# A change to a kernel

A Trainium2 kernel in raw Bass. Each change is traced through the code before it is run; then its result is given, and at the end why.

## The inputs

From the reference program:

~~~python
D_MODEL = 1024
BATCH = 1
SEQ = 2048
DEPTH = 1
CHUNK = 64
Q_BLOCK = 128
MLA_HEADS = 8
MLA_NOPE = 64
MLA_ROPE = 32
MLA_V = 64
MLA_Q_RANK = 256
MLA_KV_RANK = 128
ROPE_THETA = 10000.0
D_MLA = MLA_HEADS * MLA_V
HG_HEADS = 4
HG_DK = 128
HG_DV = 128
D_HG = HG_HEADS * HG_DV
D_MIX = D_MLA + D_HG
IN_SIZES = (MLA_Q_RANK, MLA_KV_RANK, MLA_ROPE, HG_HEADS * HG_DK, HG_HEADS * HG_DV, HG_HEADS * HG_DK, HG_HEADS * HG_DV)
IN_COLS = sum(IN_SIZES)
N_GROUPS = 4
EXPERTS_PER_GROUP = 8
N_EXPERTS = N_GROUPS * EXPERTS_PER_GROUP
TOP_K = 2
D_EXPERT = 512
MOE_BLOCK = 128
RMS_EPS = 1e-6
LN_EPS = 1e-5
ALPHA = (2.0 * DEPTH) ** 0.25
BETA = (8.0 * DEPTH) ** -0.25
kernel_name = "hybrid_mla_hgrn2_hiermoe_deepnorm"
~~~

The reference program's inputs, by name, type and shape:

~~~text
x: float32 [1, 2048, 1024]
positions: int32 [1, 2048]
w_in: float32 [1, 1024, 2464]
q_norm_g: float32 [1, 256]
w_uq: float32 [1, 256, 768]
kv_norm_g: float32 [1, 128]
w_ukv: float32 [1, 128, 1024]
mla_out_g: float32 [1, 512]
hg_lb_logits: float32 [2, 512]
hg_norm_g: float32 [1, 128]
w_out: float32 [1, 1024, 1024]
ln1_g: float32 [1, 1024]
ln1_b: float32 [1, 1024]
w_router_group: float32 [1, 1024, 4]
b_router_group: float32 [1, 4]
w_router_expert: float32 [1, 1024, 32]
b_router_expert: float32 [1, 32]
w1: float32 [1, 32, 1024, 512]
w3: float32 [1, 32, 1024, 512]
w2: float32 [1, 32, 512, 1024]
ln2_g: float32 [1, 1024]
ln2_b: float32 [1, 1024]
~~~

## The kernel

This version passes the check below. Parts that the changes do not touch are left out, as marked.

~~~python
from contextlib import ExitStack
import numpy as np
import concourse.bass as bass
from concourse import mybir
F32 = mybir.dt.float32
I32 = mybir.dt.int32
U32 = mybir.dt.uint32
F32R = mybir.dt.float32r
ALU = mybir.AluOpType
ACT = mybir.ActivationFunctionType
AX = mybir.AxisListType.X
P = 128
SEQ, DM = 2048, 1024
KT = DM // P
Q_RANK, KV_RANK, ROPE = 256, 128, 32
NOPE, VD, HEADS = 64, 64, 8
HG, DK = 4, 128
D_HG = HG * DK
NG, EPG = 4, 8
NE = NG * EPG
DE = 512
NT = SEQ // P
# ... lines 23 to 29 left out
SPAN = 256
NS = SEQ // SPAN
C = 32
NC = SPAN // C
# ... lines 34 to 37 left out
R_EXPERT, R_GROUP, R_BLOCK = 0, NE, 2 * NE
# ... lines 39 to 43 left out
class Hold:
    def __init__(self, op, cell, sem):
        self.op, self.cell, self.sem = op, cell, sem
    def __call__(self, eng, before):
        eng.wait_ge(self.sem, before)
        if self.op == "memset":
            ins = eng.memset(self.cell[:, 0:1], 0.0)
# ... lines 51 to 56 stand in the diff
    s = np.arange(P)
    c["causal"] = ((s[:, None] <= s[None, :]) & (s[:, None] // C == s[None, :] // C)).astype(np.float32)
# ... lines 59 to 98 left out
def phase_0(nc, t, d):
    with ExitStack() as ctx:
        sb = lambda name, shape, dt=F32: ctx.enter_context(nc.sbuf_tensor(name, shape, dt))
        sem = lambda name: ctx.enter_context(nc.semaphore(name))
# ... lines 103 to 163 left out
                step(v.tensor_scalar(t["trig"][:], t["trig"][:], col(C_SIGN), None, ALU.mult))
# ... lines 165 to 171 stand in the diff
        xT = sb("xT", [P, KT, SPAN])
# ... lines 173 to 184 left out
        am = sb("am", [P, 2, HG, P])
# ... lines 186 to 191 stand in the diff
        crs = sb("crs", [P, 2, SPAN])
# ... lines 193 to 195 left out
        x_loaded = sem("x_loaded"); x_turned = sem("x_turned")
# ... lines 197 to 200 left out
        cum = sem("cum"); carry = sem("carry"); gsum_ready = sem("gsum_ready"); gf_ready = sem("gf_ready"); centred = sem("centred")
        ep_ready = sem("ep_ready"); en_ready = sem("en_ready"); scaled = sem("scaled"); init = sem("a_init")
        k_turned = sem("k_turned"); kt_ready = sem("kt_ready"); a_done = sem("a_done"); a_ready = sem("a_ready")
# ... lines 204 to 208 left out
        with nc.Block() as block:
            @block.sync
            def _(sp):
                sp.dma_start(xt[:], xd[0]).then_inc(x_loaded, 16)
                def span(m, last):
                    if not last:
                        sp.wait_ge(x_turned, m * 4 + 4)
# ... lines 216 to 222 stand in the diff
            @block.tensor
            def _(pe):
                def turn_x(m):
                    pe.wait_ge(x_loaded, m * 16 + 16)
# ... lines 227 to 239 left out
                def project_f(step):
                    h, part = divmod(step, 4)
# ... lines 242 to 253 left out
                def span(m, last):
# ... lines 255 to 289 left out
                    else:
# ... lines 291 to 297 stand in the diff
                                            start=(j == lo), stop=(j == hi - 1))
                    ins.then_inc(c_sum, 1)
                    pe.wait_ge(scaled, m * 3 + 3)
# ... lines 301 to 332 left out
                    for c in range(NC):
# ... lines 334 to 343 left out
                        if not last:
                            if c == 0:
                                pe.wait_ge(a_ready, m * 2 + 2)
                            for step in (2 * c, 2 * c + 1) if c < NC - 1 else range(2 * c, 16):
                                project_f(step)
                    pe.wait_ge(osq, m * 2 + 2)
# ... lines 350 to 356 stand in the diff
            def _(act):
                def xT_part(m):
                    for n in range(0, 4, 2):
                        act.wait_ge(x_turned, m * 4 + 1 + n)
# ... lines 361 to 388 stand in the diff
                        b = B[(2 + h) % 4][:, 0:SPAN]
# ... lines 390 to 396 stand in the diff
                        nc.scalar.square(csq[:, n, :], B[b][:, 0:SPAN]).then_inc(c_sq, 1)
# ... lines 398 to 400 left out
                    for i in range(2):
# ... lines 402 to 412 stand in the diff
                        o = OB[i][:].rearrange("p (h n) -> p h n", h=HG)
                        nc.scalar.copy(ot[:, :, i * P:(i + 1) * P], o).then_inc(o_ready, 1)
                        nc.scalar.square(en[:, :, i * P:(i + 1) * P], o).then_inc(osq, 1)
                    for n in range(2):
# ... lines 417 to 423 stand in the diff
            def _(pool):
                nc.gpsimd.memset(state[:, 1], 0.0).then_inc(init, 1)
                nc.gpsimd.memset(lmx[:, :, NC:NC + 1], 0.0).then_inc(init, 1)
            @block.vector
            def _(v):
# ... lines 429 to 434 left out
                def span(m, last):
# ... lines 436 to 438 left out
                    v.reciprocal(gate[:], gate[:]).then_inc(sig_f, 1)
# ... lines 440 to 453 stand in the diff
                    v.wait_ge(carry, m * 2 + 2)
# ... lines 455 to 462 stand in the diff
                    values(1)
# ... lines 464 to 513 left out
                    v.reciprocal(rs[:], rs[:]).then_inc(r_steps, 1)
                    v.wait_ge(r_steps, m * 3 + 1)
                    v.wait_ge(o_ready, m * 2 + 2)
                    v.scalar_tensor_tensor(ot[:], ot[:], t["ghg"][:, 0:1], rs[:], ALU.mult, ALU.mult).then_inc(r_steps, 1)
# ... lines 518 to 528 stand in the diff
FIRST_BANK = [sum(BANKS[:n]) for n in range(len(ITEMS) + 1)]
NI, NBK = len(ITEMS), FIRST_BANK[len(ITEMS)]
def phase_b(nc, t, d):
    with ExitStack() as ctx:
        sb = lambda name, shape, dt=F32: ctx.enter_context(nc.sbuf_tensor(name, shape, dt))
        sem = lambda name: ctx.enter_context(nc.semaphore(name))
        psum = lambda name, n=512: ctx.enter_context(nc.psum_tensor(name, [P, n], F32))
# ... lines 536 to 552 left out
        w_loaded = sem("w_loaded"); folded = sem("folded"); rope_copied = sem("rope_copied")
        prep = sem("prep"); prep_act = sem("prep_act"); prep_dve = sem("prep_dve")
        s_done = sem("s_done"); masked = sem("masked"); mx_part = sem("mx_part"); mx_all = sem("mx_all"); nmx_ready = sem("nmx_ready")
        exp_done = sem("exp_done"); t_done = sem("t_done"); t_dve = sem("t_dve"); t_act = sem("t_act")
        pv_done = sem("pv_done"); rs_ready = sem("rs_ready"); rin_ready = sem("rin_ready"); o_out = sem("o_out")
        wq_d = d["w_uq"].rearrange("g (k p) x c -> g p k x c", p=P)
        wkv_d = d["w_ukv"]
# ... lines 560 to 581 stand in the diff
            def _(pe):
                for c in range(4):
# ... lines 584 to 598 stand in the diff
                        elif kind == "q":
# ... lines 600 to 620 left out
                    def weigh(n, gr):
# ... lines 622 to 625 left out
                        pe.wait_ge(t_dve if u % 2 == 0 else t_act, g * (NBK // 2) + u // 2 + 1)
                        for i in range(min(4, q + 1 - 4 * gr)):
                            kt_ = 4 * gr + i
                            ins = pe.matmul(OB[n % 2][:, 0:VD], prT[:, n % 2, kt_, :], vp[:, kt_, x * VD:(x + 1) * VD],
# ... lines 630 to 638 stand in the diff
                            for j in range(BANKS[n]):
# ... lines 640 to 647 left out
                        for gr in range(4):
                            if gr < turns:
# ... lines 650 to 663 stand in the diff
                        if kind == "k":
                            ins = nc.scalar.copy(kT[0:64, x, c * 512:(c + 1) * 512], b[0:64, :])
# ... lines 666 to 670 left out
                    for n in range(NI + 1):
# ... lines 672 to 681 left out
                        if n >= 1:
                            m = n - 1
                            for gr in range(BANKS[m]):
                                u = FIRST_BANK[m] + gr
                                if u % 2 == 1:
                                    w = min(4, ITEMS[m][1] + 1 - 4 * gr)
                                    act.wait_ge(t_done, g * NBK + u + 1)
                                    if m >= 2:
# ... lines 690 to 699 stand in the diff
                            v.tensor_tensor(qT[64:128, x, c * 512:(c + 1) * 512], S[n % 4][64:128, :],
                                            t["trig"][64:128, c * 512:(c + 1) * 512], ALU.mult).then_inc(prep_dve, 1)
                    for n in range(NI + 2):
# ... lines 703 to 709 stand in the diff
                                v.wait_ge(s_done, g * NBK + u + 1)
# ... lines 711 to 729 left out
                        if n >= 2:
# ... lines 731 to 734 left out
                            v.wait_ge(rs_ready, g * NI + m + 1)
                            v.reciprocal(rin[:, m:m + 1], rsa[:, m:m + 1]).then_inc(rin_ready, 1)
                            v.wait_ge(pv_done, g * NI + m + 1)
# ... lines 738 to 758 stand in the diff
        sd = sb("sd", [P, 2])
        rstd = sb("rstd", [P, 2])
        hT = sb("hT", [P, 2, KT, P])
        A = [psum(f"cA{i}") for i in range(1)]
# ... lines 763 to 770 stand in the diff
        rT = d["rT"].rearrange("(h p) n -> p h n", p=P)
# ... lines 772 to 777 stand in the diff
                step(m, False, False)
            step(STEPS - 1, False, True)
        with nc.Block() as block:
# ... lines 781 to 791 stand in the diff
                        sp.wait_ge(h_ready, m * 2 + 1 + i)
                        sp.dma_start(hd[m, i], hp[:, i]).then_inc(stored[i], 16)
                with sp.Fori(0, STEPS - 1) as m:
                    step(m, False)
                step(STEPS - 1, True)
                for i in range(2):
                    sp.wait_ge(stored[i], 16 * STEPS)
# ... lines 799 to 816 stand in the diff
                    pe.wait_ge(hT_act, n)
                    for half in range(2):
                        for k in range(4):
                            ins = pe.transpose(H[half][:, k * P:(k + 1) * P], hp[:, i, (4 * half + k) * P:(4 * half + k + 1) * P], t["ident"][:])
                        ins.then_inc(h_turned, 1)
# ... lines 822 to 838 stand in the diff
                        route(m * 2 - 1, 1)
                    project(m, 1)
# ... lines 841 to 848 stand in the diff
                logits(NT - 2, 0)
                route(NT - 1, 1)
# ... lines 851 to 859 stand in the diff
                    nc.scalar.copy(hT[:, i, 4:8, :], H[1][:].rearrange("p (k n) -> p k n", k=4)).then_inc(hT_act, 1)
                def attention(m, first):
                    for i in range(2):
# ... lines 863 to 869 stand in the diff
                        act.wait_ge(a_rs, m)
                    nc.scalar.activation(ars[:], ass[:], ACT.Sqrt, scale=1.0 / 512, bias=t["cols"][:, C_REPS:C_REPS + 1]).then_inc(a_root, 1)
                    for i in range(2):
# ... lines 873 to 875 left out
                        nc.scalar.activation(an[:, i, :], ap[:, i, :], ACT.Copy, scale=ars[:, i:i + 1]).then_inc(a_norm, 1)
                def step(m, first, last):
                    for i in range(2):
# ... lines 879 to 885 stand in the diff
# ... lines 886 to 888 left out
# ... lines 889 to 896 stand in the diff
            def _(pool):
                with pool.Fori(0, STEPS) as m:
                    for i in range(2):
                        pool.wait_ge(h_steps, m * 4 + 2 * i + 2)
# ... lines 901 to 907 stand in the diff
                    v.tensor_copy(hT[:, i, 0:4, :], H[0][:].rearrange("p (k n) -> p k n", k=4)).then_inc(hT_dve, 1)
# ... lines 909 to 925 stand in the diff
                        v.wait_ge(mixed, m * 2 + 1 + i)
                        v.wait_ge(x_loaded, m * 16 + 16)
# ... lines 928 to 942 left out
                        v.tensor_scalar(hp[:, i], hp[:, i], mv[:, i, 0:1], rstd[:, i:i + 1], ALU.subtract, ALU.mult).then_inc(h_steps, 1)
                        v.wait_ge(h_steps, m * 4 + 2 * i + 1)
                        v.tensor_tensor(hp[:, i], hp[:, i], g1[:], ALU.mult).then_inc(h_steps, 1)
# ... lines 946 to 956 stand in the diff
                logged(NT - 1)
def phase_d(nc, t, d):
    with ExitStack() as ctx:
        sb = lambda name, shape, dt=F32: ctx.enter_context(nc.sbuf_tensor(name, shape, dt))
        sem = lambda name: ctx.enter_context(nc.semaphore(name))
        rows = sb("d_rows", [P, 2 * NE + P])
        before = sb("d_before", [P, P])
# ... lines 964 to 976 left out
        wt = ctx.enter_context(nc.psum_tensor("dW", [P, 512], F32))
# ... lines 978 to 984 stand in the diff
# ... lines 985 to 1044 left out
                pairs = lambda a, w: a.rearrange("p n k -> p (n k)").unsqueeze(2).broadcast_to([P, NT * 2, w])
                count = lambda w: rows[:, R_BLOCK:R_BLOCK + w].unsqueeze(1).broadcast_to([P, NT * 2, w])
# ... lines 1047 to 1055 left out
                step(v.tensor_scalar(t["last"][:], bend[:, NE - 1:NE], -1.0, None, ALU.add))
# ... lines 1057 to 1063 left out
                step(v.tensor_copy(packed[:], order[:, 3:]))
# ... lines 1065 to 1071 stand in the diff
                act.wait_ge(steps, at["gexp"])
                nc.scalar.activation(gexp[:], gexp[:], ACT.Exp).then_inc(exps, 1)
                act.wait_ge(steps, at["de"])
                nc.scalar.activation(ee[:], de[:], ACT.Exp).then_inc(exps, 1)
            @block.tensor
            def _(pe):
                pe.wait_ge(steps, at["both"])
                b = both[:].rearrange("p n e -> p (n e)")
                pe.matmul(wt[:], before[:], b, start=True, stop=True).then_inc(ranks, 1)
                pe.matmul(al[:], t["ones"][:], b, start=True, stop=True).then_inc(ranks, 1)
# ... lines 1082 to 1088 stand in the diff
                    sp.dma_start(dst[:], d[src]).then_inc(loaded, 16)
def phase_e(nc, t, d):
    with ExitStack() as ctx:
        sb = lambda name, shape, dt=F32: ctx.enter_context(nc.sbuf_tensor(name, shape, dt))
        sem = lambda name: ctx.enter_context(nc.semaphore(name))
        psum = lambda name, n=512: ctx.enter_context(nc.psum_tensor(name, [P, n], F32))
        class Weights:
# ... lines 1096 to 1103 left out
            def words(self, o):
                return self.raw[:, bass.ds((o & 1) * self.k, self.k)]
# ... lines 1106 to 1364 left out
def phase_f(nc, t, d):
    TS = 4
    with ExitStack() as ctx:
        sb = lambda name, shape, dt=F32: ctx.enter_context(nc.sbuf_tensor(name, shape, dt))
        sem = lambda name: ctx.enter_context(nc.semaphore(name))
        g2 = sb("g2", [P, DM]); b2 = sb("b2", [P, DM])
        idx = sb("fidx", [P, TS, 2], U32); gt = sb("fgt", [P, TS, 2])
        yg = sb("yg", [P, TS, 2, DM])
        hs = sb("fhs", [P, TS, DM])
        z = sb("fz", [P, TS, DM])
# ... lines 1375 to 1381 stand in the diff
        M = NT // TS
        def steps(eng, step):
# ... lines 1384 to 1387 left out
        is_first = lambda m: isinstance(m, int) and m == 0
        is_last = lambda m: isinstance(m, int) and m == M - 1
        with nc.Block() as block:
# ... lines 1391 to 1412 left out
            def _(pool):
                hold = Hold("add", t["cell"], held)
# ... lines 1415 to 1441 left out
            def _(act):
                def weigh(m, i):
                    act.wait_ge(gt_ready, m + 1)
                    act.wait_ge(got[i], m * 32 + 32)
                    nc.scalar.activation(yg[:, i, 0], yg[:, i, 0], ACT.Copy, scale=gt[:, i, 0:1]).then_inc(first, 1)
# ... lines 1447 to 1458 stand in the diff
                    for i in range(TS):
                        earlier = i >= 1 or not is_first(m)
# ... lines 1461 to 1473 left out
            def _(v):
                hold = Hold("memset", t["cell"], held_v)
# ... lines 1476 to 1479 left out
                def combine(m, i):
# ... lines 1481 to 1501 left out
                    hold(v, n)
                    v.bn_aggr(mv[:, i], st[:, i]).then_inc(aggr, 1)
# ... lines 1504 to 1514 stand in the diff
                def step(m):
# ... lines 1516 to 1528 left out
def build(nc, d):
    with ExitStack() as ctx:
        t = {}
        def keep(ctx, name, shape, dt=F32):
# ... lines 1533 to 1539 left out
        with ExitStack() as attn:
# ... lines 1541 to 1546 left out
            with ExitStack() as proj:
# ... lines 1548 to 1550 left out
                    keep(proj, name, [P, n])
# ... lines 1552 to 1558 stand in the diff
            phase_b(nc, t, d)
# ... lines 1560 to 1563 left out
        for name, shape, dt in (("gates", [P, NT, 2], F32), ("slots", [P, NT, 2], U32),
                                ("tok", [P, NBP], I32), ("bexp", [P, NBP], I32), ("ords", [P, NBP], I32),
                                ("last", [P, 1], I32), ("idle", [P, 1], I32)):
# ... lines 1567 to 1582 left out
    for name, shape, dt in SCRATCH:
# ... lines 1584 to 1588 left out
~~~

## The check

Each version is built for the chip and then run in the instruction-level simulator with its race detector on. The run must end, and the outputs must be finite and agree with the reference within bounds. A version can fail by a data race, a semaphore race, a deadlock, NaN or inf, wrong values, a read of memory that it has not written, or a refusal by the build. The simulator fills memory that was never written with NaN and refuses most reads of bytes that still belong to an earlier tile.

## Change 1, to the kernel above

~~~diff
--- before.py
+++ after.py
@@ -51,6 +51,9 @@
         else:
             ins = eng.tensor_tensor(self.cell[:, 3:4], self.cell[:, 4:5], self.cell[:, 4:5], ALU.add)
         ins.then_inc(self.sem, 1)
+def since(eng, sem, count):
+    if not isinstance(count, int) or count > 0:
+        eng.wait_ge(sem, count)
 def shape_constants():
     c = {}
     c["ident"] = np.eye(P, dtype=np.float32)
@@ -165,7 +168,10 @@
 def phase_a(nc, t, d):
     with ExitStack() as ctx:
         sb = lambda name, shape, dt=F32: ctx.enter_context(nc.sbuf_tensor(name, shape, dt))
-        sem = lambda name: ctx.enter_context(nc.semaphore(name))
+        sems = []
+        def sem(name):
+            sems.append(nc.alloc_semaphore(name))
+            return sems[-1]
         psum = lambda name: ctx.enter_context(nc.psum_tensor(name, [P, 512], F32))
         wi = t["wi"]
         xt = sb("xt", [P, 2, DM])
@@ -186,6 +192,7 @@
         state = sb("state", [P, 2, HG, P])
         lmx = sb("lmx", [P, HG, NC + 1])
         gsum = sb("gsum", [P, HG, NC])
+        gsum2 = sb("gsum2", [P, HG, NC])
         gf = sb("gf", [P, HG, NC])
         cqr = sb("cqr", [P, 3, SPAN])
         csq = sb("csq", [P, 3, SPAN])
@@ -216,7 +223,8 @@
                         sp.dma_start(xt[:], xd[m + 1]).then_inc(x_loaded, 16)
                     sp.wait_ge(r_steps, m * 3 + 3)
                     sp.dma_start(rT[:, :, bass.ds(m * SPAN, SPAN)], ot[:]).then_inc(stored, 16)
-                with sp.Fori(0, NS - 1) as m:
+                span(0, False)
+                with sp.Fori(1, NS - 1) as m:
                     span(m, False)
                 span(NS - 1, True)
                 sp.wait_ge(stored, 16 * NS)
@@ -291,7 +299,7 @@
                         pe.wait_ge(c_sq, m * 3 + 3)
                         pe.wait_ge(c_raw, m * 3 + 3)
                         pe.wait_ge(kr_ready, m + 1)
-                    pe.wait_ge(o_root, m * 2)
+                    since(pe, o_root, m * 2)
                     for n, (lo, hi) in enumerate(((1, 3), (0, 1))):
                         for j in range(lo, hi):
                             ins = pe.matmul(UB[0][:, n * SPAN:(n + 1) * SPAN], t["ones"][:], csq[:, j, :],
@@ -350,7 +358,8 @@
                     pe.wait_ge(state_ready, m * NC + NC)
                     for n in range(2):
                         pe.matmul(UB[n][:], t["ones"][:], en[:, 2 * n:2 * n + 2, :], start=True, stop=True).then_inc(o_sum, 1)
-                with pe.Fori(0, NS - 1) as m:
+                span(0, False)
+                with pe.Fori(1, NS - 1) as m:
                     span(m, False)
                 span(NS - 1, True)
             @block.scalar
@@ -361,28 +370,28 @@
                         nc.scalar.copy(xT[:, 2 * n:2 * n + 2, :], B[(2 + n) % 4][:].rearrange("p (k n) -> p k n", k=2)).then_inc(xT_act, 1)
                 xT_part(0)
                 def span(m, last):
-                    act.wait_ge(scaled, m * 3)
-                    act.wait_ge(key_ready, m * 4)
-                    act.wait_ge(logf_ready, m * 4)
+                    since(act, scaled, m * 3)
+                    since(act, key_ready, m * 4)
+                    since(act, logf_ready, m * 4)
                     for h in range(HG):
                         act.wait_ge(projected, m * 18 + 2 + h // 2 * 2)
                         nc.scalar.activation(gate[:, h, :], B[2 + h // 2][:, h % 2 * SPAN:(h % 2 + 1) * SPAN], ACT.Exp, scale=-1.0).then_inc(f_exp, 1)
                     act.wait_ge(sig_f, m * 2 + 2)
-                    act.wait_ge(r_steps, m * 3)
+                    since(act, r_steps, m * 3)
                     for h in range(HG):
                         nc.scalar.activation(logf[:, h, :], gate[:, h, :], ACT.Ln, bias=t["lb"][:, h:h + 1],
                                              scale=t["oml"][:, h:h + 1]).then_inc(logf_ready, 1)
-                    act.wait_ge(k_turned, m * 2)
-                    act.wait_ge(a_done, m * 2)
+                    since(act, k_turned, m * 2)
+                    since(act, a_done, m * 2)
                     for h in range(HG):
                         nc.scalar.activation(key[:, h, :], gate[:, h, :], ACT.Identity, bias=t["oml"][:, h:h + 1],
                                              scale=t["noml"][:, h:h + 1]).then_inc(key_ready, 1)
                     act.wait_ge(gsum_ready, m + 1)
                     nc.scalar.activation(gf[:], gsum[:], ACT.Exp).then_inc(gf_ready, 1)
                     act.wait_ge(centred, m + 1)
-                    act.wait_ge(a_done, m * 2)
+                    since(act, a_done, m * 2)
                     nc.scalar.activation(ep[:], logf[:], ACT.Exp).then_inc(ep_ready, 1)
-                    act.wait_ge(o_sum, m * 2)
+                    since(act, o_sum, m * 2)
                     nc.scalar.activation(en[:], logf[:], ACT.Exp, scale=-1.0).then_inc(en_ready, 1)
                     for h in range(HG):
                         act.wait_ge(projected, m * 18 + 11 + h)
@@ -390,7 +399,7 @@
                         nc.scalar.copy(gin[:, h, :], b).then_inc(g_raw, 1)
                         nc.scalar.activation(sig[:, h, :], b, ACT.Exp, scale=-1.0).then_inc(g_exp, 1)
                     act.wait_ge(c_sum, m)
-                    act.wait_ge(c_steps, m * 4)
+                    since(act, c_steps, m * 4)
                     for n, (p, b) in enumerate(((15, 2), (17, 0), (18, 1))):
                         act.wait_ge(projected, m * 18 + p)
                         nc.scalar.copy(cqr[:, n, :], B[b][:, 0:SPAN]).then_inc(c_raw, 1)
@@ -402,11 +411,11 @@
                         act.wait_ge(k_turned, m * 2 + 1 + i)
                         nc.scalar.copy(kt[:, i], B[i][:].rearrange("p (h n) -> p h n", h=HG)).then_inc(kt_ready, 1)
                     act.wait_ge(c_sum, m + 1)
-                    act.wait_ge(c_steps, m * 4)
+                    since(act, c_steps, m * 4)
                     for n, rank in enumerate((Q_RANK, KV_RANK)):
                         nc.scalar.activation(crs[:, n, :], UB[0][:, n * SPAN:(n + 1) * SPAN], ACT.Sqrt, scale=1.0 / rank,
                                              bias=t["cols"][:, C_REPS:C_REPS + 1]).then_inc(c_root, 1)
-                    act.wait_ge(stored, m * 16)
+                    since(act, stored, m * 16)
                     act.wait_ge(scaled, m * 3 + 3)
                     for i in range(2):
                         act.wait_ge(inter_done, m * NC + (i + 1) * NC // 2)
@@ -417,7 +426,8 @@
                         act.wait_ge(o_sum, m * 2 + 1 + n)
                         nc.scalar.activation(rs[:, 2 * n:2 * n + 2, :], UB[n][:].rearrange("p (h n) -> p h n", h=2), ACT.Sqrt,
                                              scale=1.0 / DK, bias=t["cols"][:, C_REPS:C_REPS + 1]).then_inc(o_root, 1)
-                with act.Fori(0, NS - 1) as m:
+                span(0, False)
+                with act.Fori(1, NS - 1) as m:
                     span(m, False)
                 span(NS - 1, True)
             @block.gpsimd
@@ -440,14 +450,14 @@
                     def values(i):
                         v.wait_ge(projected, m * 18 + 5 + i)
                         if i == 0:
-                            v.wait_ge(inter_done, m * NC)
+                            since(v, inter_done, m * NC)
                         v.tensor_copy(vt[:, i, :], B[i][:]).then_inc(v_ready, 1)
                     values(0)
                     v.wait_ge(logf_ready, m * 4 + 4)
                     flat = logf[:].rearrange("p h n -> p (h n)")
                     v.tensor_tensor_scan(flat, t["restart"][:], flat, 0.0, ALU.mult, ALU.add).then_inc(cum, 1)
                     v.tensor_copy(lmx[:, :, 0:1], lmx[:, :, NC:NC + 1]).then_inc(carry, 1)
-                    v.wait_ge(cum, m + 1)
+                    v.wait_ge(cum, m * 2 + 1)
                     v.wait_ge(carry, m * 2 + 1)
                     b4 = logf[:].rearrange("p h (c s) -> p h c s", s=C)
                     v.tensor_tensor(lmx[:, :, 1:NC + 1], b4[:, :, :, C - 1], b4[:, :, :, C // 2 - 1], ALU.subtract).then_inc(carry, 1)
@@ -455,8 +465,8 @@
                     v.wait_ge(gf_ready, m)
                     v.tensor_tensor(gsum[:], b4[:, :, :, C // 2 - 1], lmx[:, :, 0:NC], ALU.add).then_inc(gsum_ready, 1)
                     v.wait_ge(gsum_ready, m + 1)
-                    v.tensor_copy(gsum2[:], b4[:, :, :, C // 2 - 1]).then_inc(mid_ready, 1)
-                    v.wait_ge(mid_ready, m + 1)
+                    v.tensor_copy(gsum2[:], b4[:, :, :, C // 2 - 1]).then_inc(cum, 1)
+                    v.wait_ge(cum, m * 2 + 2)
                     bc = logf[:].rearrange("p h (c s) -> p (h c) s", s=C)
                     mid = gsum2[:].rearrange("p h c -> p (h c)").unsqueeze(2).broadcast_to([P, HG * NC, C])
                     v.tensor_tensor(bc, bc, mid, ALU.subtract).then_inc(centred, 1)
@@ -518,11 +528,12 @@
                     v.wait_ge(r_steps, m * 3 + 2)
                     v.wait_ge(silu, m * 3 + 3)
                     v.tensor_tensor(ot[:], ot[:], gin[:], ALU.mult).then_inc(r_steps, 1)
-                gsum2 = sb("gsum2", [P, HG, NC])
-                mid_ready = sem("mid_ready")
-                with v.Fori(0, NS - 1) as m:
+                span(0, False)
+                with v.Fori(1, NS - 1) as m:
                     span(m, False)
                 span(NS - 1, True)
+        nc.clear_and_free_semaphores(sems)
+        nc.all_engine_barrier()
 QT_ORDER = [q for i in range(NT // 2) for q in (i, NT - 1 - i)]
 ITEMS = [(x, q) for x in range(2) for q in QT_ORDER]
 BANKS = [(q + 4) // 4 for _, q in ITEMS]
@@ -560,22 +571,24 @@
         PREP = [("k", x, c) for x in range(2) for c in range(4)] + [("q", x, c) for x in range(2) for c in range(4)] + \
                [("v", 0, c) for c in range(4)]
         NP = len(PREP)
+        def pairs(eng, pair):
+            pair(0)
+            with eng.Fori(1, HEADS // 2) as g:
+                pair(g)
         with nc.Block() as block:
             @block.sync
             def _(sp):
                 def weights(g):
                     if not isinstance(g, int) or g > 0:
-                        sp.wait_ge(prep, g * NP)
+                        since(sp, prep, g * NP)
                     sp.dma_start(wq[:], wq_d[g]).then_inc(w_loaded, 16)
                     sp.dma_start(wk[:], wkv_d[g, 0]).then_inc(w_loaded, 16)
                     sp.dma_start(wv[:], wkv_d[g, 1]).then_inc(w_loaded, 16)
                 weights(0)
-                w = d["w_out"][0].rearrange("(k p) n -> p k n", p=P)
-                for dst, src in ((t["ga"][:], d["mla_out_g"]), (t["wo"][:, 0:4], w[:, 0:4]), (t["wo"][:, 4:8], w[:, 4:8]),
-                                 (t["wr"][:], d["w_router"].rearrange("(k p) n -> p k n", p=P)),
-                                 (t["rb"][:], d["b_router"].broadcast_to([P, NG + NE])),
-                                 (t["g1"][:], d["ln1_g"].broadcast_to([P, DM])), (t["b1"][:], d["ln1_b"].broadcast_to([P, DM]))):
-                    sp.dma_start(dst, src).then_inc(t["c_loaded"], 16)
+                for name, src in (("ga", d["mla_out_g"]), ("wr", d["w_router"].rearrange("(k p) n -> p k n", p=P)),
+                                  ("rb", d["b_router"].broadcast_to([P, NG + NE])), ("g1", d["ln1_g"].broadcast_to([P, DM])),
+                                  ("b1", d["ln1_b"].broadcast_to([P, DM]))):
+                    sp.dma_start(t[name][:], src).then_inc(t["c_loaded"], 16)
                 with sp.Fori(1, HEADS // 2) as g:
                     weights(g)
             @block.tensor
@@ -584,15 +597,15 @@
                     ins = pe.matmul(S[c][64:128, :], t["fold"][0:64, 64:128], t["krp"][0:64, c * 512:(c + 1) * 512],
                                     start=True, stop=True, tile_position=(0, 64))
                     ins.then_inc(folded, 1)
-                with pe.Fori(0, HEADS // 2) as g:
+                def pair(g):
                     pe.wait_ge(w_loaded, g * 48 + 48)
-                    pe.wait_ge(exp_done, g * NBK)
+                    since(pe, exp_done, g * NBK)
                     pe.wait_ge(rope_copied, 8)
                     for n, (kind, x, c) in enumerate(PREP):
                         if n >= 4:
                             pe.wait_ge(prep_act, g * NP + n - 3)
-                        if n >= 8:
-                            pe.wait_ge(prep_dve, g * 8 + min(n - 4 - 8 + 1, 8)) if n >= 12 else None
+                        if n >= 12:
+                            pe.wait_ge(prep_dve, g * 8 + min(n - 4 - 8 + 1, 8))
                         b = S[n % 4]
                         if kind == "k":
                             ins = pe.matmul(b[0:64, :], wk[:, x, :], t["ckvn"][:, c * 512:(c + 1) * 512], start=True, stop=True)
@@ -630,9 +643,9 @@
                                             start=(kt_ == 0), stop=(kt_ == q))
                         if gr == BANKS[n] - 1:
                             ins.then_inc(pv_done, 1)
-                    pe.wait_ge(o_out, g * NI)
-                    pe.wait_ge(t_dve, g * (NBK // 2))
-                    pe.wait_ge(t_act, g * (NBK // 2))
+                    since(pe, o_out, g * NI)
+                    since(pe, t_dve, g * (NBK // 2))
+                    since(pe, t_act, g * (NBK // 2))
                     for n in range(NI + 2):
                         if n < NI:
                             x, q = ITEMS[n]
@@ -650,14 +663,15 @@
                                 turn(n - 1, gr)
                             if gr < weighs:
                                 weigh(n - 2, gr)
+                pairs(pe, pair)
             @block.scalar
             def _(act):
                 for c in range(4):
                     act.wait_ge(folded, c + 1)
                     for x in range(2):
                         nc.scalar.copy(kT[64:128, x, c * 512:(c + 1) * 512], S[c][64:128, :]).then_inc(rope_copied, 1)
-                with act.Fori(0, HEADS // 2) as g:
-                    act.wait_ge(pv_done, g * NI)
+                def pair(g):
+                    since(act, pv_done, g * NI)
                     for n, (kind, x, c) in enumerate(PREP):
                         act.wait_ge(prep, g * NP + n + 1)
                         b = S[n % 4]
@@ -690,10 +704,11 @@
                                         act.wait_ge(pv_done, g * NI + m - 1)
                                     nc.scalar.copy(prT[:, m % 2, 4 * gr:4 * gr + w, :],
                                                    TB[1][:, 0:w * P].rearrange("p (i c) -> p i c", i=w)).then_inc(t_act, 1)
+                pairs(act, pair)
             @block.vector
             def _(v):
-                with v.Fori(0, HEADS // 2) as g:
-                    v.wait_ge(pv_done, g * NI)
+                def pair(g):
+                    since(v, pv_done, g * NI)
                     for n, (kind, x, c) in enumerate(PREP):
                         if kind == "q":
                             v.wait_ge(prep, g * NP + n + 1)
@@ -703,7 +718,7 @@
                         if n < NI:
                             x, q = ITEMS[n]
                             nb = BANKS[n]
-                            v.wait_ge(exp_done, g * NBK)
+                            since(v, exp_done, g * NBK)
                             for j in range(nb):
                                 u = FIRST_BANK[n] + j
                                 w = min(512, (q + 1) * P - j * 512)
@@ -738,21 +753,23 @@
                             v.wait_ge(rin_ready, g * NI + m + 1)
                             v.tensor_scalar(t["ao"][:, q, bass.ds(g * (2 * VD) + x * VD, VD)], OB[m % 2][:, 0:VD],
                                             rin[:, m:m + 1], None, ALU.mult).then_inc(o_out, 1)
+                pairs(v, pair)
 def phase_c(nc, t, d):
     with ExitStack() as ctx:
         sb = lambda name, shape, dt=F32: ctx.enter_context(nc.sbuf_tensor(name, shape, dt))
         sem = lambda name: ctx.enter_context(nc.semaphore(name))
         psum = lambda name, n=512: ctx.enter_context(nc.psum_tensor(name, [P, n], F32))
-        wo, wr, rb, ga, g1, b1 = (t[n] for n in ("wo", "wr", "rb", "ga", "g1", "b1"))
+        wr, rb, ga, g1, b1 = (t[n] for n in ("wr", "rb", "ga", "g1", "b1"))
         c_loaded = t["c_loaded"]
+        wh = sb("wo_hi", [P, KT, DM], F32R); wl = sb("wo_lo", [P, KT, DM], F32R)
         rts = sb("rts", [P, 4, 2 * P])
+        rh = sb("rts_hi", [P, 2, 4, P], F32R); rl = sb("rts_lo", [P, 2, 4, P], F32R)
         xs = sb("xs", [P, 2, DM])
         ap = sb("ap", [P, 2, 512])
-        asq = sb("asq", [P, 2, 512])
         ass = sb("ass", [P, 2])
         ars = sb("ars", [P, 2])
         an = sb("an", [P, 2, 512])
-        anT = sb("anT", [P, 2, 4, P])
+        ah = sb("anT_hi", [P, 2, 4, P], F32R); al = sb("anT_lo", [P, 2, 4, P], F32R)
         hp = sb("hp", [P, 2, DM])
         st = sb("st", [P, 2, 2, 6])
         mv = sb("mv", [P, 2, 2])
@@ -763,8 +780,8 @@
         M = [psum(f"cM{i}") for i in range(4)]
         H = [psum(f"cH{i}") for i in range(2)]
         L = psum("cL")
-        scaled = sem("wo_scaled"); r_loaded = sem("r_loaded"); x_loaded = sem("xc_loaded")
-        a_picked = sem("a_picked"); a_sum = sem("a_sum"); a_root = sem("a_root"); a_rs = sem("a_rs"); a_norm = sem("a_norm"); a_turned = sem("a_turned"); anT_ready = sem("anT_ready")
+        r_loaded = sem("r_loaded"); x_loaded = sem("xc_loaded")
+        a_picked = sem("a_picked"); a_sum = sem("a_sum"); a_root = sem("a_root"); a_rs = sem("a_rs"); a_norm = sem("a_norm"); a_turned = sem("a_turned"); ah_ready = sem("ah_ready"); al_ready = sem("al_ready"); rh_ready = sem("rh_ready"); rl_ready = sem("rl_ready"); wh_ready = sem("wh_ready"); wl_ready = sem("wl_ready")
         mixed = sem("mixed"); res = sem("res"); stats = sem("stats"); aggr = sem("aggr"); root = sem("root"); rstd_ready = sem("rstd_ready")
         normed = sem("normed"); h_steps = sem("h_steps"); h_ready = sem("h_ready"); stored = [sem("h_stored0"), sem("h_stored1")]
         h_turned = sem("h_turned"); hT_dve = sem("hT_dve"); hT_act = sem("hT_act"); l_done = sem("l_done"); l_ready = sem("l_ready")
@@ -772,6 +789,11 @@
         xd = d["x"][0].rearrange("(s i p) n -> s p i n", p=P, i=2)
         hd = d["h"].rearrange("(s i p) n -> s i p n", p=P, i=2)
         STEPS = NT // 2
+        held = sem("hold_c")
+        W_ORDER = (4, 5, 6, 7, 0, 1, 2, 3)
+        w_loaded = [sem(f"wo_loaded{i}") for i in range(4)]
+        def words(n):
+            return hp[:, n % 4] if n % 4 < 2 else hT[:, n % 4 - 2].rearrange("p k n -> p (k n)")
         def steps(eng, step):
             step(0, True, False)
             with eng.Fori(1, STEPS - 1) as m:
@@ -781,11 +803,16 @@
             @block.sync
             def _(sp):
                 sp.dma_start(rts[:], rT[:, :, 0:2 * P]).then_inc(r_loaded, 16)
+                w = d["w_out"][0].rearrange("(k p) n -> p k n", p=P)
+                for n, k in enumerate(W_ORDER):
+                    if n >= 4:
+                        sp.wait_ge(wl_ready, n - 3)
+                    sp.dma_start(words(n), w[:, k]).then_inc(w_loaded[n % 4], 16)
                 sp.dma_start(xs[:], xd[0]).then_inc(x_loaded, 16)
                 def step(m, last):
                     for i in range(2):
                         if i == 1 and not last:
-                            sp.wait_ge(mixed, m * 2 + 2)
+                            sp.wait_ge(rl_ready, m * 2 + 2)
                             sp.dma_start(rts[:], rT[:, :, bass.ds((m + 1) * 2 * P, 2 * P)]).then_inc(r_loaded, 16)
                             sp.wait_ge(res, m * 4 + 4)
                             sp.dma_start(xs[:], xd[m + 1]).then_inc(x_loaded, 16)
@@ -799,18 +826,32 @@
             @block.tensor
             def _(pe):
                 def project(m, i):
-                    pe.wait_ge(anT_ready, m * 2 + i + 1)
                     if i > 0 or not isinstance(m, int) or m > 0:
                         pe.wait_ge(res, m * 4 + 2 * i - 2)
-                    for part in range(2):
-                        if part == 1:
-                            pe.wait_ge(r_loaded, m * 16 + 16)
+                    for part in (1, 0):
+                        if i == 0 and isinstance(m, int) and m == 0:
+                            pe.wait_ge(wl_ready, 8 - 4 * part)
+                        hi, lo = (ah, al) if part == 0 else (rh, rl)
+                        pe.wait_ge(ah_ready if part == 0 else rh_ready, m * 2 + i + 1)
+                        pe.wait_ge(al_ready if part == 0 else rl_ready, m * 2 + i + 1)
                         for half in range(2):
+                            at = slice(half * 512, (half + 1) * 512)
                             for k in range(4):
-                                lhs = anT[:, i, k, :] if part == 0 else rts[:, k, i * P:(i + 1) * P]
-                                ins = pe.matmul(M[2 * i + half][:], lhs, wo[:, 4 * part + k, half * 512:(half + 1) * 512],
-                                                start=(part == 0 and k == 0), stop=(part == 1 and k == 3))
+                                w = wh[:, 4 * part + k, at], wl[:, 4 * part + k, at]
+                                for n, (x, y) in enumerate(((hi, w[0]), (lo, w[0]), (hi, w[1]))):
+                                    ins = pe.matmul(M[2 * i + half][:], x[:, i, k, :], y, start=(part == 1 and k == 0 and n == 0),
+                                                    stop=(part == 0 and k == 3 and n == 2))
+                        if part == 1 and i == 0:
+                            turn_a(m, 1)
                     ins.then_inc(mixed, 1)
+                def turn_a(m, i):
+                    pe.wait_ge(a_norm, m * 2 + i + 1)
+                    if i > 0 or not isinstance(m, int) or m > 0:
+                        pe.wait_ge(ah_ready, m * 2 + i)
+                        pe.wait_ge(al_ready, m * 2 + i)
+                    for k in range(4):
+                        ins = pe.transpose(A[0][:, k * P:(k + 1) * P], an[:, i, k * P:(k + 1) * P], t["ident"][:])
+                    ins.then_inc(a_turned, 1)
                 def route(n, i):
                     pe.wait_ge(h_ready, n + 1)
                     pe.wait_ge(hT_dve, n)
@@ -822,17 +863,12 @@
                 def logits(n, i):
                     pe.wait_ge(hT_dve, n + 1)
                     pe.wait_ge(hT_act, n + 1)
-                    pe.wait_ge(l_ready, n)
+                    pe.wait_ge(l_ready, n + 1)
                     for k in range(KT):
                         ins = pe.matmul(L[:, 0:NG + NE], hT[:, i, k, :], wr[:, k, :], start=(k == 0), stop=(k == KT - 1))
                     ins.then_inc(l_done, 1)
                 def step(m, first):
-                    for i in range(2):
-                        pe.wait_ge(a_norm, m * 2 + i + 1)
-                        pe.wait_ge(anT_ready, m * 2 + i)
-                        for k in range(4):
-                            ins = pe.transpose(A[0][:, k * P:(k + 1) * P], an[:, i, k * P:(k + 1) * P], t["ident"][:])
-                        ins.then_inc(a_turned, 1)
+                    turn_a(m, 0)
                     project(m, 0)
                     if not first:
                         logits(m * 2 - 2, 0)
@@ -841,8 +877,7 @@
                     if not first:
                         logits(m * 2 - 1, 1)
                     route(m * 2, 0)
-                pe.wait_ge(c_loaded, 7 * 16)
-                pe.wait_ge(scaled, 4)
+                pe.wait_ge(c_loaded, 5 * 16)
                 step(0, True)
                 with pe.Fori(1, STEPS) as m:
                     step(m, False)
@@ -851,9 +886,12 @@
                 logits(NT - 1, 1)
             @block.scalar
             def _(act):
-                act.wait_ge(c_loaded, 7 * 16)
-                for k in range(4):
-                    nc.scalar.activation(wo[:, k], wo[:, k], ACT.Identity, scale=ga[:, k:k + 1]).then_inc(scaled, 1)
+                act.wait_ge(c_loaded, 5 * 16)
+                def split_r(m, i):
+                    act.wait_ge(r_loaded, m * 16 + 16)
+                    if not isinstance(m, int) or m > 0:
+                        act.wait_ge(mixed, m * 2 + i - 1)
+                    nc.scalar.copy(rh[:, i], rts[:, :, i * P:(i + 1) * P]).then_inc(rh_ready, 1)
                 def turned(n, i):
                     act.wait_ge(h_turned, 2 * n + 2)
                     act.wait_ge(l_done, n)
@@ -863,7 +901,7 @@
                         if not first or i > 0:
                             act.wait_ge(a_sum, m * 2 + i)
                         act.wait_ge(a_picked, m + 1)
-                        nc.scalar.activation(asq[:, i, :], ap[:, i, :], ACT.Square,
+                        nc.scalar.activation(an[:, i, :], ap[:, i, :], ACT.Square,
                                              accum_out=ass[:, i:i + 1]).then_inc(a_sum, 1)
                     act.wait_ge(a_sum, m * 2 + 2)
                     if not first:
@@ -879,7 +917,7 @@
                         act.wait_ge(a_turned, m * 2 + 1 + i)
                         if not first:
                             act.wait_ge(mixed, m * 2 + i - 1)
-                        nc.scalar.copy(anT[:, i], A[0][:].rearrange("p (k n) -> p k n", k=4)).then_inc(anT_ready, 1)
+                        nc.scalar.copy(ah[:, i], A[0][:].rearrange("p (k n) -> p k n", k=4)).then_inc(ah_ready, 1)
                     if not last:
                         attention(m + 1, False)
                     for i in range(2):
@@ -889,8 +927,18 @@
                         nc.scalar.activation(sd[:, i:i + 1], mv[:, i, 1:2], ACT.Sqrt, bias=t["cols"][:, C_LEPS:C_LEPS + 1]).then_inc(root, 1)
                         if i == 0 and not first:
                             turned(m * 2 - 1, 1)
+                        if not last:
+                            split_r(m + 1, i)
                     turned(m * 2, 0)
+                split_r(0, 0)
+                split_r(0, 1)
                 attention(0, True)
+                for n, k in enumerate(W_ORDER):
+                    act.wait_ge(w_loaded[n % 4], n // 4 * 16 + 16)
+                    if k < 4:
+                        nc.scalar.activation(wh[:, k], words(n), ACT.Copy, scale=ga[:, k:k + 1]).then_inc(wh_ready, 1)
+                    else:
+                        nc.scalar.copy(wh[:, k], words(n)).then_inc(wh_ready, 1)
                 steps(act, step)
                 turned(NT - 1, 1)
             @block.gpsimd
@@ -901,7 +949,7 @@
                         nc.gpsimd.tensor_tensor(hp[:, i], hp[:, i], b1[:], ALU.add).then_inc(h_ready, 1)
             @block.vector
             def _(v):
-                hold = Hold("memset", t["cell"], sem("hold_c"))
+                hold = Hold("memset", t["cell"], held)
                 def turned(n, i):
                     v.wait_ge(h_turned, 2 * n + 1)
                     v.wait_ge(l_done, n)
@@ -909,17 +957,26 @@
                 def logged(n):
                     v.wait_ge(l_done, n + 1)
                     v.tensor_tensor(t["lg"][:, bass.ds(n, 1), :], L[:, 0:NG + NE].unsqueeze(1), rb[:].unsqueeze(1), ALU.add).then_inc(l_ready, 1)
-                v.wait_ge(c_loaded, 7 * 16)
+                v.wait_ge(c_loaded, 5 * 16)
                 def pick(m):
                     if not isinstance(m, int) or m > 0:
                         v.wait_ge(a_norm, m * 2)
                     v.tensor_scalar(ap[:], t["ao"][:, bass.ds(m * 2, 2), :], 1.0, None, ALU.mult).then_inc(a_picked, 1)
+                def split_r(m, i):
+                    v.wait_ge(rh_ready, m * 2 + i + 1)
+                    v.tensor_tensor(rl[:, i], rts[:, :, i * P:(i + 1) * P], rh[:, i].bitcast(F32), ALU.subtract).then_inc(rl_ready, 1)
+                def split_a(m, i):
+                    v.wait_ge(ah_ready, m * 2 + i + 1)
+                    v.tensor_tensor(al[:, i], A[0][:].rearrange("p (k n) -> p k n", k=4), ah[:, i].bitcast(F32),
+                                    ALU.subtract).then_inc(al_ready, 1)
                 def invert(m):
                     v.wait_ge(a_root, m + 1)
                     v.reciprocal(ars[:], ars[:]).then_inc(a_rs, 1)
                 def step(m, first, last):
                     if not last:
                         pick(m + 1)
+                    split_a(m, 0)
+                    split_a(m, 1)
                     if not last:
                         invert(m + 1)
                     for i in range(2):
@@ -946,11 +1003,24 @@
                         if i == 0 and not first:
                             logged(m * 2 - 2)
                             turned(m * 2 - 1, 1)
+                        if not last:
+                            split_r(m + 1, i)
                     if not first:
                         logged(m * 2 - 1)
                     turned(m * 2, 0)
+                v.wait_ge(c_loaded, 5 * 16)
+                v.memset(t["cell"][:, 1:2], 0.0).then_inc(l_ready, 1)
                 pick(0)
+                split_r(0, 0)
+                split_r(0, 1)
                 invert(0)
+                for n, k in enumerate(W_ORDER):
+                    v.wait_ge(wh_ready, n + 1)
+                    if k < 4:
+                        v.scalar_tensor_tensor(wl[:, k], words(n), ga[:, k:k + 1], wh[:, k].bitcast(F32),
+                                               ALU.mult, ALU.subtract).then_inc(wl_ready, 1)
+                    else:
+                        v.tensor_tensor(wl[:, k], words(n), wh[:, k].bitcast(F32), ALU.subtract).then_inc(wl_ready, 1)
                 steps(v, step)
                 logged(NT - 2)
                 turned(NT - 1, 1)
@@ -978,7 +1048,7 @@
         al = ctx.enter_context(nc.psum_tensor("dA", [P, 512], F32))
         tk = ctx.enter_context(nc.psum_tensor("dT", [P, 512], F32))
         loaded = sem("d_loaded"); steps = sem("dve_d_steps"); exps = sem("d_exps"); ranks = sem("d_ranks")
-        placed = sem("placed"); at = {}
+        at = {}
         with nc.Block() as block:
             @block.vector
             def _(v):
@@ -1065,7 +1135,7 @@
                 for back in (2, 1, 0):
                     step(v.scalar_tensor_tensor(packed[:], packed[:], float(FIELD), order[:, back:back + NBP - 1], ALU.mult, ALU.add))
                 step(v.tensor_copy(t["ords"][:, 0:NBP - 1], packed[:]))
-                v.wait_ge(placed, 1)
+                v.wait_ge(ranks, 3)
                 step(v.tensor_copy(t["tok"][:], tk[:, 0:NBP]))
             @block.scalar
             def _(act):
@@ -1082,7 +1152,7 @@
                 pe.wait_ge(steps, at["at_blk"])
                 for n in range(2 * NT):
                     ins = pe.matmul(tk[:, 0:NBP], at_row[:, n], at_blk[:, n], start=(n == 0), stop=(n == 2 * NT - 1))
-                ins.then_inc(placed, 1)
+                ins.then_inc(ranks, 1)
             @block.sync
             def _(sp):
                 for dst, src in ((rows, "rows"), (before, "before"), (restart, "restart_tiles"), (token, "token")):
@@ -1375,7 +1445,7 @@
         st = sb("fst", [P, TS, 2, 6]); mv = sb("fmv", [P, TS, 2]); sd = sb("fsd", [P, TS]); rstd = sb("frstd", [P, TS]); nmr = sb("fnmr", [P, TS])
         loaded = sem("f_loaded"); idx_ready = sem("f_idx"); gt_ready = sem("f_gt"); got = [sem(f"f_got{i}") for i in range(TS)]
         h_loaded = [sem(f"f_h{i}") for i in range(TS)]; first = sem("f_first"); second = sem("f_second"); stats = sem("f_stats"); aggr = sem("f_aggr")
-        root = sem("f_root"); rst = sem("f_rst"); nm = sem("f_nm"); normed = sem("f_normed"); scaled = sem("f_scaled"); done = sem("f_done"); stored = [sem(f"f_stored{i}") for i in range(TS)]
+        root = sem("f_root"); factored = sem("f_factored"); normed = sem("f_normed"); scaled = sem("f_scaled"); done = sem("f_done"); stored = [sem(f"f_stored{i}") for i in range(TS)]
         held = sem("hold_f"); held_v = sem("hold_fv")
         hd = d["h"].rearrange("(m i p) n -> m i p n", i=TS, p=P)
         od = d["out"][0].rearrange("(m i p) n -> m i p n", i=TS, p=P)
@@ -1447,12 +1517,10 @@
                 def take_root(m, i):
                     j = i % TS
                     act.wait_ge(aggr, m * TS + i + 1)
-                    if not is_first(m):
-                        act.wait_ge(rst, m * TS + i + 1 - TS)
                     nc.scalar.activation(sd[:, j:j + 1], mv[:, j, 1:2], ACT.Sqrt, bias=t["cols"][:, C_LEPS:C_LEPS + 1]).then_inc(root, 1)
                 def norm(m, i):
                     j = i % TS
-                    act.wait_ge(nm, m * TS + i + 1)
+                    act.wait_ge(factored, (m * TS + i) * 2 + 2)
                     nc.scalar.activation(z[:, j], z[:, j], ACT.Identity, scale=rstd[:, j:j + 1],
                                          bias=nmr[:, j:j + 1]).then_inc(normed, 1)
                 def step(m):
@@ -1504,11 +1572,9 @@
                 def factors(m, i):
                     n, j = m * TS + i, i % TS
                     v.wait_ge(root, n + 1)
-                    if not is_first(m):
-                        v.wait_ge(normed, n + 1 - TS)
-                    v.reciprocal(rstd[:, j:j + 1], sd[:, j:j + 1]).then_inc(rst, 1)
-                    v.wait_ge(rst, n + 1)
-                    v.scalar_tensor_tensor(nmr[:, j:j + 1], mv[:, j, 0:1], -1.0, rstd[:, j:j + 1], ALU.mult, ALU.mult).then_inc(nm, 1)
+                    v.reciprocal(rstd[:, j:j + 1], sd[:, j:j + 1]).then_inc(factored, 1)
+                    v.wait_ge(factored, n * 2 + 1)
+                    v.scalar_tensor_tensor(nmr[:, j:j + 1], mv[:, j, 0:1], -1.0, rstd[:, j:j + 1], ALU.mult, ALU.mult).then_inc(factored, 1)
                 def gain(m, i):
                     v.wait_ge(normed, m * TS + i + 1)
                     v.tensor_tensor(z[:, i % TS], z[:, i % TS], g2[:], ALU.mult).then_inc(scaled, 1)
@@ -1552,7 +1618,7 @@
                 phase_0(nc, t, d)
                 phase_a(nc, t, d)
             keep(attn, "ao", [P, NT, HEADS * VD])
-            for name, shape in (("wo", [P, KT, DM]), ("wr", [P, KT, NG + NE]), ("rb", [P, NG + NE]), ("ga", [P, 4]),
+            for name, shape in (("wr", [P, KT, NG + NE]), ("rb", [P, NG + NE]), ("ga", [P, 4]),
                                 ("g1", [P, DM]), ("b1", [P, DM])):
                 keep(attn, name, shape)
             t["c_loaded"] = attn.enter_context(nc.semaphore("c_loaded"))
~~~

### Trace

1. Hunks in order.
   - `since` helper: skips waits whose count is the Python integer 0.
   - Phase A: semaphores come from `alloc_semaphore` and are cleared at the end. `gsum2` is allocated early, `mid_ready` is folded into `cum`, and trip 0 is peeled.
   - Phase B: pair 0 is peeled, and `wo` leaves the constant loads.
   - Phase C: `wo` becomes F32R `wh`/`wl`, staged through `hp` and `hT`. `rts` gets `rh`/`rl`, and `anT` becomes `ah`/`al`. `asq` goes and its scratch moves to `an`. `l_ready` gains an initial increment, and projection parts run in the order 1, 0.
   - Phase D: `placed` becomes `ranks` 3.
   - Phase F: `rst` and `nm` become `factored`, and two waits are removed.
   - Build: `wo` is no longer kept.

2. Phase A, `cum`. The scan increments to 2m+1 and `v.wait_ge(cum, m * 2 + 1)` follows. The `gsum2` copy increments to 2m+2 and its wait follows. For m=0 the values are 1, 2; m=3: 7, 8; m=7: 15, 16. Both increments come from VectorE with a wait between, so neither wait can be met by the wrong one.

3. Phase A, peel. `span(0)`, `Fori(1, NS - 1)` and `span(NS - 1)` give 0, 1..6, 7 on sync, tensor, scalar and vector. Skipped waits had threshold 0. `stored` is awaited to 16*NS before the block ends. The clear comes after the block and the all-engine barrier after the clear. Is the clear ordered after each engine's last wait? It sits outside `with nc.Block()`, so this rests on the block's end joining the engines. That cannot be settled from printed lines, and remains a small risk.

4. Phase B. Pairs are 0, then 1..3, as before. PE's old guard `n >= 8` did something only at `n >= 12`, so it is equivalent. The constant DMAs are `ga, wr, rb, g1, b1`, which is five, matching `c_loaded` 5*16 on all three users.

5. Phase C weight staging. `words(n)` is `hp[:,0]`, `hp[:,1]`, `hT[:,0]`, `hT[:,1]`, each 1024 floats. Loads 0..3 go straight in. Load n≥4 waits `wl_ready` n-3, meaning item n-4 is split. VectorE's `wl` waits `wh_ready` n+1, so ScalarE's read is over too. The `w_loaded[n % 4]` targets are 16 then 32, one semaphore per slot, so two DMAs in flight never share a count. This respects the Trainium skill's DMA page, which warns against sharing. Order 4..7, 0..3 matches `wl_ready` 4 for part 1 and 8 for part 0. `ga` scales only k<4 in both halves.

6. Can `hp` or `hT` be overwritten while still holding weights? VectorE writes `hp` in step 0 after its own eight `wl` operations and after `mixed` 1, which needs `wl_ready` 8. ScalarE writes `hT` after `h_turned`, which follows the same matmuls. Closed.

7. `an` as scratch for Square: in step m ScalarE first waits `a_turned` 2m+1 and 2m+2, so both transposes have read `an` before `attention(m + 1)` writes it. The two writes inside attention are separated by `act.wait_ge(a_sum, m * 2 + 2)`.

8. Bank `A[0]`. PE writes tile (m,0), ScalarE copies to `ah`, VectorE waits `ah_ready` and then reads for `al`. `turn_a(m, 1)` waits `ah_ready` 2m+1 and `al_ready` 2m+1; `turn_a(m, 0)` waits 2m on both. ScalarE's second read needs `a_turned` 2m+2, itself after `al_ready` 2m+1. No two engines meet in the bank, as the Trainium skill's PSUM page requires.

9. `M` banks. Part 1 opens with `start` at k=0, n=0 and part 0 closes at k=3, n=2. The two halves use different banks, and the intervening transpose writes `A[0]`, so no open group loses its bits. `res` 4m-2 and 4m protect the previous reads. Banks total 1+4+2+1 = 8.

10. `rts`, `rh`, `rl`. The next load waits `rl_ready` 2m+2, both splits done. `split_r(m+1, i)` on ScalarE waits `mixed` 2m+i+1, exactly project(m,i), the last reader; VectorE inherits this through `rh_ready`. `ah[i]` waits `mixed` 2m+i-1, project(m-1,i); `al` inherits that.

11. Does ScalarE's `split_r(m+1, 0)` deadlock? It waits `r_loaded` 16m+32. Sync issues that at i=1, after `h_ready` 2m+1. That needs GpSimd after VectorE's gain for i=0, which needs root(0), already issued by ScalarE. VectorE issues the gain and then `logged(2m-2)`, `turned(2m-1, 1)` before its own `split_r`. PE supplies those after project(m,0). Sync's load precedes its `res` 4m+4 wait. For m=0, `r_loaded` 32 needs `h_ready` 1; `xs` was issued after the weight loads. No cycle; the last step skips the split.

12. Does `turn_a(m, 1)` inside project(m,0) deadlock? It needs `a_norm` 2m+2, from attention(m) in the previous step. `rh`/`rl` 2m+1 also come from step m-1. VectorE's `split_a(m, 1)` precedes `invert(m+1)`, while attention(m+1) needs only `pick(m+1)`, issued first. Before step 0 the order is pick, both splits, invert, weights; ScalarE's is splits, attention, weights. They agree.

13. `l_ready`: memset of `cell[:, 1:2]` gives 1. `logits(n)` waits n+1, which is the initial one plus `logged` 0..n-1. n=0 needs 1; n=1 needs `logged(0)`, issued in step 1 at i=0 before PE's `logits(1)`; n=14 needs 15, reached by `logged(13)`. Column 1 is apart from the hold's column 0.

14. Dtypes. F32R tiles are written as F32R by ScalarE and VectorE, read back through `.bitcast(F32)`, and both matmul operands are F32R. hi*hi + lo*hi + hi*lo loses only the lo*lo term. SBUF inputs of the splits start at partition 0, so the VectorE quadrant hang does not arise.

15. Space. Phase C nets about +32 KiB for the weight pair, +12 KiB for the new splits and -4 KiB for `asq`, near 40 KiB. Visible phase C tiles: 64 (weights) + 32 (`ao`) + 56 (`xs`, `rts`, splits, `ap`, `an`, `hp`, `hT`) + 8 + about 2 = 162 KiB. The rest of `attn` is left out. `trig`, `ckvn`, `krp` and a two-plane query latent would be near 40 KiB, giving about 202 against roughly 208. The exact total cannot be formed.

16. Phase D: PE increments `ranks` 1, 2, then 3 after `at_blk`; the final wait of 3 has a single completion. Phase F: VectorE makes `factored` 2n+1, waits, then 2n+2; norm waits 2n+2. The removed `rst` wait guarded `sd[j]`: the reciprocal of n-4 is awaited on VectorE before a later `aggr` for n. The removed `normed` wait guarded `rstd`/`nmr`: `gain` of n-4 waits `normed` n-3 on VectorE. That it precedes `factors` of n depends on the left-out `step`. Reuse of `z[j]` by the combine of n makes that order needed anyway.

17. Weighing. No certain fault was found. Residual risks are the clear after phase A, total space in phase C, and the left-out order in phase F. The riskiest new access is the write of `rh`/`rl` for m+1 while PE projects step m, closed by `act.wait_ge(mixed, m * 2 + i - 1)` called with m+1. The forecast is a pass.

Verdict before the run: it passes the check (chance of passing: 80 in 100).

### Result

The version passed the check.

## Why change 1 passed

A near version failed with a semaphore race:

~~~text
SemaphoreRace: SP (I-1910) increments semaphore 105:w_loaded from 0 to 16 but is not ordered after Pool (I-1906), which cleared it: on hardware the increment may land before that and be discarded.
~~~

From that version to this one:

~~~diff
--- before.py
+++ after.py
@@ -534,4 +534,5 @@
                 span(NS - 1, True)
         nc.clear_and_free_semaphores(sems)
+        nc.all_engine_barrier()
 QT_ORDER = [q for i in range(NT // 2) for q in (i, NT - 1 - i)]
 ITEMS = [(x, q) for x in range(2) for q in QT_ORDER]
~~~

Change 1 takes phase A's semaphores from `nc.alloc_semaphore` and returns them with `nc.clear_and_free_semaphores(sems)`, so a later phase may receive the same hardware semaphore. The next line, `nc.all_engine_barrier()`, keeps this right.

The near version lacks only that line. Its message says SP increments `105:w_loaded` from 0 to 16 but is not ordered after Pool, which cleared it. The increment is likely the first weight load of phase B: `weights(0)` issues `sp.dma_start(wq[:], wq_d[g]).then_inc(w_loaded, 16)`, and for g = 0 no semaphore wait stands before it. Pool performs the clear on its own instruction stream. Without the barrier SP can reach the DMA first, and the late clear would discard the 16.

The rule comes from the message: an increment must be ordered after the clear of its semaphore. The Trainium skill's architecture page states that engines run in parallel and synchronize only through semaphores. With the barrier, no engine enters phase B until Pool has passed the clear.

Phase C's reuse is closed by printed waits: `rl_ready` before `rts` is reloaded, `mixed` before `rh` is rewritten, and `wl_ready` before a staging slot is reloaded.

The trace in hindsight. Step 3 came nearest. It placed the barrier after the clear, but asked only whether the clear follows the last waits. It never asked whether phase B's first increment follows the clear, which is what the near version failed on. The pass was reached without closing that risk.

Step 15 is false in "+ 56": `xs` 8, `rts` 4, the four splits 16, `ap` 4, `an` 4, `hp` 8 and `hT` 8 make 52 KiB. "162 KiB" should be 158, and "about 202" becomes about 198. Its further 40 KiB rested on left-out allocations.

Step 12 is false in "needs only `pick(m+1)`". `attention(m + 1)` also passes `act.wait_ge(a_rs, m)` with m+1, which `invert(m)` meets, and its last activations scale by `ars`, which `invert(m + 1)` rewrites after the root. There is still no cycle, because `split_a(m, 1)`, which VectorE issues before that `invert(m + 1)`, needs only the `ah` copies that ScalarE issues before `attention(m + 1)`.

Step 16 relied on the left-out phase F `step`. The pass settles, for the simulator, the doubts about the clear, the space and phase F's order.

To carry over. When a change clears and frees semaphores between phases, check both sides of the clear: the last waits before it, and the first increment by any engine other than the one that clears on a reused semaphore after it, which needs a barrier or wait behind the clear.
